# A change to a kernel

A Trainium2 kernel in raw Bass. Each change is traced through the code before it is run; then its result is given, and at the end why.

## The inputs

From the reference program:

~~~python
D_MODEL = 1024
BATCH = 1
SEQ = 512
DEPTH = 2
N_MIXERS = 2
N_NSA_LAYERS = (DEPTH + N_MIXERS - 1) // N_MIXERS
N_DIFF_LAYERS = DEPTH // N_MIXERS
REL_BUCKETS = 32
REL_MAX_DIST = 128
N_BIAS_MAPS = 16
NSA_HEADS = 16
NSA_GROUPS = 4
NSA_HPG = NSA_HEADS // NSA_GROUPS
NSA_HEAD_DIM = D_MODEL // NSA_HEADS
NSA_WIDTH = NSA_HEADS * NSA_HEAD_DIM
NSA_KV = NSA_GROUPS * NSA_HEAD_DIM
CMP_BLOCK = 32
CMP_STRIDE = 16
CMP_HIDDEN = 2 * NSA_HEAD_DIM
SEL_BLOCK = 64
SEL_TOPK = 8
WINDOW = 512
NSA_QBLOCK = 64
NSA_SPLIT_SIZES = [NSA_WIDTH] + [NSA_KV] * 6 + [3 * NSA_HEADS, NSA_WIDTH]
NSA_IN = sum(NSA_SPLIT_SIZES)
DIFF_HEADS = 8
DIFF_HALF = D_MODEL // (2 * DIFF_HEADS)
DIFF_VDIM = 2 * DIFF_HALF
DIFF_WIDTH = DIFF_HEADS * DIFF_VDIM
DIFF_IN = 4 * DIFF_WIDTH
DIFF_QBLOCK = 128
NEG = -1e30
BIG = 1e9
EPS = 1e-6
N_A_LAYERS = DEPTH // 2
N_B_LAYERS = DEPTH - N_A_LAYERS
HEAD_DIM = 64
RWKV_HEADS = D_MODEL // HEAD_DIM
DECAY_LORA = 64
AAA_LORA = 64
GATE_LORA = 160
def setup_inputs(seed=0):
    out = dict(first_inputs(seed))
    for name, value in second_inputs(seed + 1).items():
        if name != "x":
            out[name + "_2"] = value
    return out
def setup_inputs(seed=0):
    import zlib
    import numpy as np
    out = dict(_drawn_inputs(seed))
    spreads = {}
    factors = {'w_decay1_2': 8.0, 'w_decay2_2': 8.0, 'gn_b_2': 5.724, 'sinks_2': 8.0, 'conv_b_2': 5.84}
    for name, (base, spread) in spreads.items():
        noise = np.random.default_rng([zlib.crc32(name.encode()), seed]).standard_normal(out[name].shape)
        drawn = base * np.exp(spread * noise) if base else spread * noise
        out[name] = __import__('jax').numpy.asarray(drawn.astype(out[name].dtype))
    for name, factor in factors.items():
        out[name] = (out[name] * factor).astype(out[name].dtype)
    return out
~~~

## The kernel

This version passes the check below. Parts that the changes do not touch are left out, as marked.

~~~python
from contextlib import ExitStack
import numpy as np
import concourse.bass as bass
from concourse import mybir
ALU = mybir.AluOpType
ACT = mybir.ActivationFunctionType
AX = mybir.AxisListType.X
F32 = mybir.dt.float32
BF16 = mybir.dt.bfloat16
F32R = mybir.dt.float32r
P = 128
T = 512
NT = T // P
D = 1024
KD = D // P
NEG = -1e30
EPS = 1e-6
HEADS, GROUPS, HPG, DH = 16, 4, 4, 64
# ... lines 19 to 21 left out
NCP = 32
# ... lines 23 to 28 left out
RH = 16
GN_EPS = 64e-5
DECAY_SCALE = float(np.exp(-0.5))
BLK = 32
CH = 64
NCH = T // CH
# ... lines 35 to 52 left out
C_HEADROWS = C_SCAN + CH
C_WINDOW = C_HEADROWS + RH
# ... lines 55 to 62 left out
    chunk, at = r // CH, r % CH
# ... lines 64 to 67 left out
    for at in (14, 46):
# ... lines 69 to 73 left out
V_B = 128
# ... lines 75 to 78 left out
class Env:
# ... lines 80 to 89 left out
        self.ps = ctx.enter_context(nc.psum_tensor("ps", [P, 8, 512], F32))
        self.at = 0
# ... lines 92 to 100 left out
        self.const = self.take(N_CONST)
        self.vec = self.take(N_VEC)
        self.post_g_at = self.at
        self.post_g = self.take(D)
# ... lines 105 to 109 left out
        self.small_at = self.at
# ... lines 111 to 113 left out
        self.proj_ready = self.sem("proj_ready")
        self.proj_taken = self.sem("proj_taken")
# ... lines 116 to 152 left out
    def take(self, *shape, at=None):
        n = int(np.prod(shape))
        if at is None:
            at = self.at
            self.at += n + -n % 8
        assert at + n <= self.words, (at + n, self.words)
        self.buffers += 1
        v = self.nc.alloc_sbuf_tensor_at(f"buffer{self.buffers}", [P, n], F32, offset=self.arena_base + 4 * at)[:]
        if len(shape) == 2:
            v = v.rearrange("p (a b) -> p a b", a=shape[0])
        if len(shape) == 3:
            v = v.rearrange("p (a b c) -> p a b c", a=shape[0], b=shape[1])
        return v
    def take_r(self, name, a, b, at=None):
        if at is None:
            at = self.at
            self.at += a * b
        assert at + a * b <= self.words, (at + a * b, self.words)
        return self.nc.alloc_sbuf_tensor_at(name, [P, a, b], F32R, offset=self.arena_base + 4 * at)[:]
    def load(self, src, split=True):
# ... lines 173 to 179 left out
        for ld, (n, col) in self.gain_of.items():
# ... lines 181 to 203 left out
    def fetch(self, sp, ld):
        src, k, n, _, _ = self.loads[ld]
# ... lines 206 to 257 left out
def project_features(env, pe, ld, rhs, g, cols=P, ready=None, tokens=slice(0, T), bank=None, between=None, lows=None):
# ... lines 259 to 278 left out
        mm = nc.tensor.matmul(out, lo[:, k, :], rhs[0][:, k, tokens], start=False, stop=(k == KD - 1))
# ... lines 280 to 282 left out
def project_tokens(env, pe, lds, lhs, g, kd=KD, elsewhere=0, turns=None, ready=None, ending=None, low_banks=None, places=(4, 5, 6, 7), free=None):
# ... lines 284 to 360 left out
def load_tokens(env, w, c0, n, kd=KD):
# ... lines 362 to 370 left out
def load_features(env, w, c0, n, cols=P):
# ... lines 372 to 381 left out
        self.env = env
# ... lines 383 to 390 left out
class Setup(Stage):
# ... lines 392 to 394 left out
        at = env.area + KD * T + 2 * GROUPS * T
# ... lines 396 to 411 left out
        env, io, nc = self.env, self.env.io, self.env.nc
# ... lines 413 to 417 left out
    def load_vectors(self, sp):
# ... lines 419 to 424 left out
        vec = lambda a: a.rearrange("(k p) -> k p", p=P)
# ... lines 426 to 441 left out
        env, nc = self.env, self.env.nc
# ... lines 443 to 449 left out
        env, nc = self.env, self.env.nc
# ... lines 451 to 478 left out
        env, nc = self.env, self.env.nc
# ... lines 480 to 487 left out
        env, nc = self.env, self.env.nc
# ... lines 489 to 495 left out
class Renorm:
    def __init__(self, env, g_row, u):
        self.env, self.g_row, self.u = env, g_row, u
# ... lines 499 to 507 left out
        env = self.env
        if self.g_row is not None:
            pool.dma_start(env.next_g, self.g_row.partition_broadcast(P)).then_inc(env.next_g_arrived, 16)
    def square(self, act, step, i):
        env, nc = self.env, self.env.nc
        step(nc.scalar.activation(env.uT[:, :, i * P:(i + 1) * P], env.x[:, i, :].rearrange("p (k t) -> p k t", t=P),
                                  ACT.Square, accum_out=self.ssq[:, i:i + 1]))
        nc.scalar.activation(self.rms[:, i:i + 1], self.ssq[:, i:i + 1], ACT.Sqrt, scale=1.0 / D,
                             bias=env.eps).then_inc(env.rms_ready, 1)
    def gain(self, dve, i):
        env, nc = self.env, self.env.nc
# ... lines 519 to 521 left out
    def scale(self, dve, i):
        env, nc = self.env, self.env.nc
# ... lines 524 to 530 left out
    def unit(self, act, i):
        act.wait_ge(self.env.rstd_ready, self.n + i + 1)
        self.env.nc.scalar.activation(self.un[:, i, :], (self.env.x if self.g_row is None else self.un)[:, i, :], ACT.Copy,
                                      scale=self.rstd[:, i:i + 1]).then_inc(self.env.un_ready, 1)
    def turn(self, pe, i):
        env, nc = self.env, self.env.nc
# ... lines 537 to 544 left out
        env, nc = self.env, self.env.nc
# ... lines 546 to 548 left out
    def low(self, dve, i):
        env, nc = self.env, self.env.nc
        if len(self.u) == 2:
            dve.wait_ge(env.uhi_ready, self.hi_n + i + 1)
            nc.vector.tensor_tensor(self.u[1][:, :, i * P:(i + 1) * P], self.turned(i),
                                    self.u[0][:, :, i * P:(i + 1) * P].bitcast(F32),
                                    ALU.subtract).then_inc(env.uT_ready, 1)
# ... lines 556 to 559 left out
class Norm(Stage):
# ... lines 561 to 567 left out
    def scalar(self, act, step):
        env, norm = self.env, self.norm
        act.wait_ge(self.setup.rows_zeroed, 1)
        env.nc.scalar.activation(env.sqrt_junk, env.eps, ACT.Sqrt)
        def square(i):
            act.wait_ge(self.setup.x_arrived[min(i, 2)], 16)
            norm.square(act, step, i)
# ... lines 575 to 595 left out
class Output(Stage):
    def __init__(self, env, w_out, g_row, oT, o=None, z=None, kd=KD, following=None, before=None, rows=None):
# ... lines 598 to 600 left out
        self.before = before
# ... lines 602 to 624 left out
        env, nc = self.env, self.env.nc
# ... lines 626 to 639 left out
        env = self.env
# ... lines 641 to 650 left out
        project_tokens(env, pe, self.lds, self.oT, self.g0, self.kd, elsewhere=elsewhere, turns=turns, ready=ready,
                       ending=ending, low_banks=low_banks)
# ... lines 653 to 669 left out
    def scalar(self, act, step):
        env, nc = self.env, self.env.nc
# ... lines 672 to 682 left out
        def square(i):
            act.wait_ge(env.proj_ready, self.g0 + 2 * i + 2)
            step(nc.scalar.activation(self.y[:, i, :].rearrange("p (b n) -> p b n", b=2),
                                      env.ps[:, 2 * i:2 * i + 2, :], ACT.Square, accum_out=self.ssq[:, i:i + 1]))
            nc.scalar.activation(self.rms[:, i:i + 1], self.ssq[:, i:i + 1], ACT.Sqrt, scale=1.0 / D,
                                 bias=env.eps).then_inc(env.yrms_ready, 1)
# ... lines 689 to 736 left out
        env = self.env
# ... lines 738 to 757 left out
        env, nc = self.env, self.env.nc
# ... lines 759 to 810 left out
    def low(self, dve, k):
        env = self.env
        dve.wait_ge(env.oT_hi_ready, self.ot0 + k + 1)
        env.nc.vector.tensor_tensor(self.oT[1][:, k, :], self.turned(k), self.oT[0][:, k, :].bitcast(F32),
                                    ALU.subtract).then_inc((env.oT_even_ready, env.oT_odd_ready)[k % 2], 1)
class NsaProject(Stage):
# ... lines 817 to 827 left out
        at = D + 6 * width
# ... lines 829 to 831 left out
        env, nc = self.env, self.env.nc
# ... lines 833 to 844 left out
        project_features(env, pe, ld, u, g, cols=3 * HEADS, bank=self.m.GATE_BANK)
# ... lines 846 to 858 left out
    def scalar(self, act, step):
        env, nc, m = self.env, self.env.nc, self.m
# ... lines 861 to 865 left out
        for j, (ld, g) in enumerate(self.kvc):
# ... lines 867 to 869 left out
            for half in range(2):
                src = env.bank(g)[64 * half:64 * half + 64, :].rearrange("p (c r two) -> p two r c", r=8, two=2)
# ... lines 872 to 893 left out
class NsaCompressed(Stage):
# ... lines 895 to 912 left out
        self.hid_ready = env.sem("hid_ready")
# ... lines 914 to 926 left out
    def tensor(self, pe):
        env, nc, m = self.env, self.env.nc, self.m
# ... lines 929 to 933 left out
        def hidden(kv):
            src = (m.kcT, m.vcT)[kv]
# ... lines 936 to 1022 left out
        env, nc, m = self.env, self.env.nc, self.m
        def split(k):
            env.split_hi(act, self.z[min(k, KD - 1)][0] + max(k - KD + 1, 0))
        def take(k):
            act.wait_ge(env.proj_ready, self.z[k][1] + 1)
            nc.scalar.activation(m.z[:, k, :], env.ps[:, k % 2, :], ACT.Silu).then_inc(env.proj_taken, 1)
# ... lines 1029 to 1059 left out
    def vector(self, dve, step):
        env, nc, m = self.env, self.env.nc, self.m
        col = lambda n: m.cstat[:, n, :].rearrange("p (s h) -> p s h", s=2)
        heads = lambda x: x.rearrange("p s (h c) -> p s h c", c=NCP)
        wide = lambda c: c.unsqueeze(3).to_broadcast([P, 2, HEADS // 2, NCP])
        pc = heads(m.pc)
        def take(i):
            dve.wait_ge(self.bias_ready, i + 1)
            if i >= 2:
                dve.wait_ge(self.p_ready, i - 1)
            nc.vector.tensor_copy(m.sc[:, i % 2, :, :], env.ps[:, 6, :].rearrange("p (s c) -> p s c", s=2)).then_inc(self.bias_taken, 1)
            dve.wait_ge(self.bias_taken, i + 1)
            dve.wait_ge(self.s_ready, i + 1)
            for odd in range(2):
                part = m.sc[:, i % 2, :, :].rearrange("p s (h two c) -> p s h two c", two=2, c=NCP)[:, :, :, odd, :]
                add = nc.vector.tensor_tensor(part, env.ps[:, 7 - 5 * odd, 0:256].rearrange("p (s h c) -> p s h c", s=2, c=NCP),
                                              part, ALU.add)
            add.then_inc(self.s_taken, 1)
            dve.wait_ge(self.s_taken, i + 1)
# ... lines 1079 to 1086 left out
        for kv in range(2):
            dve.wait_ge(self.hid_ready, kv + 1)
# ... lines 1089 to 1098 left out
        for i in range(NT):
# ... lines 1100 to 1102 left out
            nc.vector.tensor_tensor(sc, sc, wide(col(0)), ALU.subtract).then_inc(self.shifted, 1)
# ... lines 1104 to 1111 left out
            nc.vector.tensor_tensor(pc, pc, wide(col(2)), ALU.mult).then_inc(self.p_scaled, 1)
# ... lines 1113 to 1129 left out
class PairAttend(Attend):
# ... lines 1131 to 1144 left out
    def invert(self, dve, u):
        at = self.slot(u, 0)
        dve.wait_ge(self.p_ready, 2 * u + 2)
        self.env.nc.vector.reciprocal(self.m.scale[:, at:at + 2], self.m.psum[:, at:at + 2]).then_inc(self.inverse_ready, 1)
class NsaAttend(PairAttend):
# ... lines 1150 to 1164 left out
        env, nc, m = self.env, self.env.nc, self.m
# ... lines 1166 to 1199 left out
        for step in range(n_pairs + self.AHEAD + 1):
# ... lines 1201 to 1206 left out
    def scalar(self, act, step):
        env, nc, m = self.env, self.env.nc, self.m
# ... lines 1209 to 1214 left out
        def copy(u):
            n = P * (self.pairs[u][1] + 1)
            act.wait_ge(self.pT_ready, 2 * u + 2)
            if u >= 2:
                act.wait_ge(self.pv_done, u - 1)
            nc.scalar.activation(m.pT[u % 2][:, 1, 0:n], env.ps[:, 5, 0:n], ACT.Copy).then_inc(self.act_copied, 1)
# ... lines 1221 to 1239 left out
    def gpsimd(self, pool, step):
        nc, m = self.env.nc, self.m
        def scale(u):
# ... lines 1243 to 1254 left out
        def low(k):
            pool.wait_ge(self.hi_ready, k + 1)
            nc.gpsimd.tensor_tensor(m.o_lo[:, k, :], m.oT[:, k, :], m.o_hi[:, k, :].bitcast(F32),
                                    ALU.subtract).then_inc(self.lo_ready, 1)
# ... lines 1259 to 1267 left out
    def vector(self, dve, step):
        env, nc, m = self.env, self.env.nc, self.m
# ... lines 1270 to 1279 left out
        def copy(u):
            n = P * (self.pairs[u][1] + 1)
            dve.wait_ge(self.pT_ready, 2 * u + 1)
            if u >= 2:
                dve.wait_ge(self.pv_done, u - 1)
            nc.vector.tensor_copy(m.pT[u % 2][:, 0, 0:n], env.ps[:, 4, 0:n]).then_inc(self.pT_copied, 1)
        def take(k):
            dve.wait_ge(self.pv_done, self.per * (k + 1))
            o = m.oT[:, k, :]
            nc.vector.tensor_tensor(o, env.ps[:, 6 + k % 2, :], o, ALU.add).then_inc(self.o_taken, 1)
# ... lines 1290 to 1306 left out
        nc.vector.tensor_tensor(m.o_lo[:, last, :], o, m.o_hi[:, last, :].bitcast(F32),
                                ALU.subtract).then_inc(self.lo_ready_last, 1)
# ... lines 1309 to 1312 left out
        at = env.area
        def take(*shape):
            nonlocal at
            v = env.take(*shape, at=at)
            at += int(np.prod(shape))
            return v
# ... lines 1319 to 1327 left out
        at = lo_at
# ... lines 1329 to 1334 left out
        self.hid = strips[:, 13, :]
# ... lines 1336 to 1348 left out
        self.nmax, self.psum, self.scale = small(8), small(8), small(8)
# ... lines 1350 to 1356 left out
    def __init__(self, env, at=None):
        self.env, self.at = env, env.area if at is None else at
# ... lines 1359 to 1365 left out
        take = Area(env)
# ... lines 1367 to 1380 left out
class DiffProject(Stage):
# ... lines 1382 to 1402 left out
        env, u = self.env, self.m.u
# ... lines 1404 to 1415 left out
    def scalar(self, act, step):
        env, nc, m = self.env, self.env.nc, self.m
        env.split_hi(act, self.k[0][0])
        for j, (ld, g) in enumerate(self.k):
            env.split_hi(act, ld + 1)
            act.wait_ge(env.proj_ready, g + 1)
            nc.scalar.activation(m.kT[:, j, :], env.bank(g), ACT.Copy).then_inc(env.proj_taken, 1)
        for k, (ld, g) in enumerate(self.z):
            env.split_hi(act, ld + 1)
            act.wait_ge(env.proj_ready, g + 1)
# ... lines 1426 to 1430 left out
        for n in range(2 * NT):
            act.wait_ge(env.proj_ready, g + n + 1)
            nc.scalar.activation(m.v[:, n // 2, 512 * (n % 2):512 * (n % 2) + 512], env.ps[:, n, :],
                                 ACT.Copy).then_inc(env.proj_taken, 1)
        for j, (ld, g) in enumerate(self.q):
            env.split_hi(act, min(ld + 1, self.q[-1][0]))
            act.wait_ge(env.proj_ready, g + 1)
            nc.scalar.activation(m.qT[:, j, :], env.ps[:, self.q_bank(j), :], ACT.Copy,
                                 scale=DH ** -0.5).then_inc(env.proj_taken, 1)
# ... lines 1440 to 1454 left out
class DiffAttend(Attend):
# ... lines 1456 to 1476 left out
        env, nc, m = self.env, self.env.nc, self.m
# ... lines 1478 to 1485 left out
        env, nc, m = self.env, self.env.nc, self.m
# ... lines 1487 to 1507 left out
        for step in range(n_units + self.AHEAD + 1):
# ... lines 1509 to 1516 left out
    def scalar(self, act, step):
        env, nc, m = self.env, self.env.nc, self.m
# ... lines 1519 to 1526 left out
        def copy(u):
            n = P * (self.units[u][0] + 1)
            act.wait_ge(self.pT_ready, u + 1)
            if u >= 2:
                act.wait_ge(self.pv_done, u - 1)
            nc.scalar.activation(m.pT[:, u % 2, 0:n], env.ps[:, 4 + u % 2, 0:n], ACT.Copy).then_inc(self.pT_copied, 1)
        def square(b):
            act.wait_ge(self.o_taken, b + 1)
            if b >= 2:
                act.wait_ge(self.ms_ready, b - 1)
            nc.scalar.activation(m.sq[:, b % 2, :], self.four(b), ACT.Square).then_inc(self.squared, 1)
# ... lines 1538 to 1557 left out
    def vector(self, dve, step):
        env, nc, m = self.env, self.env.nc, self.m
        n_units = len(self.units)
        c2 = (1.0 - LAMBDA_INIT) ** 2
        heads = lambda x: x.rearrange("p (h d) -> p h d", d=P)
# ... lines 1563 to 1583 left out
        def take(b):
            dve.wait_ge(self.pv_done, 4 * b + 4)
            inv = m.inv[:, 8 * (b % 2):8 * (b % 2) + 8].rearrange("p (u two) -> p u two", two=2)[:, :, 0:1]
            nc.vector.tensor_tensor(heads(self.four(b)), heads(env.ps[:, 6 + b % 2, :]), inv.to_broadcast([P, 4, P]),
                                    ALU.mult).then_inc(self.o_taken, 1)
# ... lines 1589 to 1628 left out
class FfnUp(Stage):
# ... lines 1630 to 1647 left out
        env, nc = self.env, self.env.nc
        for n, ld in enumerate(self.lds):
            project_features(env, pe, ld, self.m.u, self.g0 + n, tokens=LATE if n < 3 else slice(0, T))
    def col(self, which, half, j):
        at = V_CONV + 176 * self.layer + 44 * which + FT * half + j
        return self.env.vec[:, at:at + 1]
    def gpsimd(self, pool, step):
        self.env.split_lo(pool, self.lds[-1] + 3)
    def scalar(self, act, step):
        env, nc, m = self.env, self.env.nc, self.m
# ... lines 1658 to 1666 left out
        for j in range(FT):
            for half in range(2):
# ... lines 1669 to 1671 left out
                act.wait_ge(env.proj_ready, g + 1)
                if j >= 2:
                    act.wait_ge(self.product_ready, self.tiles_before + j - 1)
                nc.scalar.activation(m.conv[:, 2 * (j % 2) + half, :], env.bank(g), ACT.Identity,
                                     scale=self.col(2, half, j), bias=self.col(3, half, j)).then_inc(self.scaled, 1)
# ... lines 1677 to 1684 left out
    def vector(self, dve, step):
        env, nc, m = self.env, self.env.nc, self.m
# ... lines 1687 to 1691 left out
        def act_lo(j):
            dve.wait_ge(self.act_hi_ready, self.tiles_before + j + 1)
            nc.vector.tensor_tensor(m.act[1][:, j, :], m.gelu[:, j % 2, :], m.act[0][:, j, :].bitcast(F32),
                                    ALU.subtract).then_inc(self.act_done, 1)
# ... lines 1696 to 1713 left out
        at = env.area
# ... lines 1715 to 1717 left out
        take = Area(env, env.big_at)
# ... lines 1719 to 1722 left out
        take = Area(env)
# ... lines 1724 to 1729 left out
        self.nmax, self.psum, self.scale = take(8), take(8), take(8)
class KvProject(Stage):
# ... lines 1732 to 1743 left out
        env = self.env
        for ld, g in self.keys:
            project_features(env, pe, ld, self.m.u, g, tokens=LATE)
        project_tokens(env, pe, self.values[0], self.m.u, self.values[1], elsewhere=len(self.keys))
# ... lines 1748 to 1751 left out
    def scalar(self, act, step):
        env, nc, m = self.env, self.env.nc, self.m
        env.split_hi(act, self.keys[0][0])
        for j, (ld, g) in enumerate(self.keys):
            env.split_hi(act, ld + 1)
            act.wait_ge(env.proj_ready, g + 1)
# ... lines 1758 to 1764 left out
        for i in range(NT):
            act.wait_ge(env.proj_ready, g + i + 1)
            nc.scalar.activation(m.v[:, i, :], env.ps[:, 4 + i, 0:256], ACT.Copy).then_inc(env.proj_taken, 1)
class SwaProject(Stage):
# ... lines 1769 to 1784 left out
        env = self.env
# ... lines 1786 to 1792 left out
    def scalar(self, act, step):
        env, nc = self.env, self.env.nc
        env.split_hi(act, self.q[0][0])
        for j, (ld, g) in enumerate(self.q):
# ... lines 1797 to 1801 left out
            act.wait_ge(env.proj_ready, g + 1)
            nc.scalar.activation(self.m.q[:, j, :], env.ps[:, self.q_bank(j), :], ACT.Copy,
                                 scale=DH ** -0.5).then_inc(env.proj_taken, 1)
# ... lines 1805 to 1810 left out
class SwaAttend(PairAttend):
# ... lines 1812 to 1840 left out
        n, at = self.width(u) + 1, self.slot(u, st)
# ... lines 1842 to 1846 left out
        env, nc, m = self.env, self.env.nc, self.m
# ... lines 1848 to 1870 left out
        for step in range(n_pairs + self.AHEAD + 1):
# ... lines 1872 to 1879 left out
    def pT(self, u):
        n = self.width(u)
        src = self.env.ps[:, 4 + u % 2, :].rearrange("p (s t) -> p s t", s=2)[:, :, 0:n]
        return self.m.pT[:, u % 2, :, 0:n], src
    def scalar(self, act, step):
        env, nc, m = self.env, self.env.nc, self.m
        n_pairs = len(self.pairs)
        def copy(u):
            act.wait_ge(self.pT_ready, u + 1)
            if u >= 2:
                act.wait_ge(self.pv_done, u - 1)
            dst, src = self.pT(u)
            nc.scalar.activation(dst, src, ACT.Copy).then_inc(self.act_copied, 1)
# ... lines 1893 to 1906 left out
    def gpsimd(self, pool, step):
# ... lines 1908 to 1915 left out
        def scale(u):
            pool.wait_ge(self.inverse_ready, u + 1)
            for st in range(2):
                at = self.slot(u, st)
                p = m.p[:, at, 0:self.width(u)]
                nc.gpsimd.tensor_scalar(p, p, m.scale[:, at:at + 1], one, ALU.mult, ALU.mult).then_inc(self.p_scaled, 1)
# ... lines 1922 to 1928 left out
    def vector(self, dve, step):
        env, nc, m = self.env, self.env.nc, self.m
# ... lines 1931 to 1940 left out
        def copy(u):
            dve.wait_ge(self.pT_ready, u + 1)
            if u >= 2:
                dve.wait_ge(self.pv_done, u - 1)
            dst, src = self.pT(u)
            nc.vector.tensor_copy(dst, src).then_inc(self.pT_copied, 1)
        def low(k):
            dve.wait_ge(self.hi_ready, k + 1)
            nc.vector.tensor_tensor(m.u[1][:, k, :], env.ps[:, 6 + k % 2, :], m.u[0][:, k, :].bitcast(F32),
                                    ALU.subtract).then_inc(self.lo_ready, 1)
# ... lines 1951 to 1962 left out
class RwkvMemory:
    def __init__(self, env):
        slot = lambda n: env.area + n * KD * T
        take = Area(env)
# ... lines 1967 to 1971 left out
        take.at = slot(6)
# ... lines 1973 to 1975 left out
        self.hid = [env.take_r("lora_hi", 1, T, at=hid_at), env.take_r("lora_lo", 1, T, at=hid_at + T)]
        self.sg = take(2, T)
        self.hid_raw = self.sg[:, 0, :]
        s0, s2, s3, s4 = [env.take_r(name, KD, T, at=slot(n)) for name, n in
                          (("mix_k_hi", 0), ("mix_k_lo", 2), ("mix_g_lo", 3), ("mix_g_hi", 4))]
        turned, big = env.take_r("mix_r_hi", KD, T, at=env.uT_at), env.take_r("mix_v_lo", KD, T, at=env.big_at)
        u_at = [slot(4) - 2 * KD, slot(3) - 4 * KD]
        self.u = [env.take_r(name, KD, T + 2, at=at) for name, at in zip(("lora_u_hi", "lora_u_lo"), u_at)]
        self.before_u = [u[:, :, 0:2].bitcast(F32) for u in self.u]
# ... lines 1985 to 1991 stand in the diff
        self.z = self.decay
        core = Area(env, env.uT_at)
        self.ring = []
        for n in range(2):
            at = core if n == 0 else Area(env, env.part_at)
            ring = {"A": at(8, P), "K": at(8, P), "tok": at(2, 4, P)}
# ... lines 1998 to 2002 left out
        self.squares = core(2, 512)
        assert core.at <= env.uT_at + 2 * KD * T, core.at
        self.outer = env.take(256, at=env.small_at)
        flat = lambda at: env.take(BLK, BLK, at=at)
        self.blkA, self.blkXT = flat(env.post_g_at), flat(env.pair_at)
# ... lines 2008 to 2011 left out
        self.rk = [env.take(2, T, at=env.post_g_at), env.take(2, T, at=env.pair_at)]
        self.bonus_rows = env.take(T, at=slot(6))
        take = Area(env, env.stat_at + 64)
        self.coef = take(KD, NCH)
        self.bonus = take(NT, RH)
# ... lines 2017 to 2023 stand in the diff
        self.o = self.kk.rearrange("p k (i f) -> p i k f", i=NT)
class RwkvProject(Stage):
    K, G = 0, 1
    MIX = [2, 5, 3, 0]
    MIXED_V, MIXED_R = 2, 3
    R, V = 2, 3
    WEIGHT, SPREAD, GROW, SHRINK, NORM, GATE, MIXED, BLOCKS, KEEPS = 2, 3, 4, 5, 4, 5, 5, 6, 7
    V_PLACES = [(2, 3, 0, 1), (4, 5, 6, 7)]
    def __init__(self, env, m, core):
# ... lines 2033 to 2040 left out
        self.lora_g = env.group()
# ... lines 2042 to 2044 left out
        env.gains_issued = 2
# ... lines 2046 to 2050 left out
        for n, ld in enumerate(self.g1):
            env.release(ld, env.proj_ready, self.gate_group(n) + 1)
        env.release(self.second, env.proj_ready, env.groups)
        self.r = load_features(env, w[0], 0, D)
        self.v = [load_tokens(env, w[2], 512 * half, 512) for half in range(2)]
        core.v_groups = [g for _, g in self.v]
        core.load_gate()
        s = env.sem
        self.u_low = s("u_low_ready")
# ... lines 2060 to 2065 stand in the diff
        self.grow_ready, self.shrink_ready = s("decay_grow_ready"), s("decay_shrink_ready")
        self.grow_taken, self.shrink_taken = s("decay_grow_taken"), s("decay_shrink_taken")
        self.weight_ready, self.weight_taken = s("k_weight_ready"), s("k_weight_taken")
        self.turned_b = s("b_ready")
# ... lines 2070 to 2073 left out
    def mix_weights(self, pool, step):
        env, tt = self.env, self.env.nc.gpsimd.tensor_tensor
        plain, late = [env.whole(ld) for ld in self.lora_lds]
        mu = lambda n: env.vec[:, V_MU + 8 * n:V_MU + 8 * n + KD].unsqueeze(2).to_broadcast([P, KD, 64])
        for before in self.m.before_u:
# ... lines 2079 to 2084 left out
        tt(plain, plain, late, ALU.subtract).then_inc(env.gained, 1)
    def high_u(self, act, i):
        env = self.env
        act.wait_ge(env.un_turned, self.norm.n + i + 1)
        env.nc.scalar.activation(self.m.u[0][:, :, 2 + i * P:2 + (i + 1) * P], self.norm.turned(i), ACT.Copy).then_inc(env.uhi_ready, 1)
    def low_u(self, dve, i):
        env, (hi, lo), tok = self.env, self.m.u, slice(2 + i * P, 2 + (i + 1) * P)
        dve.wait_ge(env.uhi_ready, self.uhi_n + i + 1)
        env.nc.vector.tensor_tensor(lo[:, :, tok], self.norm.turned(i), hi[:, :, tok].bitcast(F32),
                                    ALU.subtract).then_inc(self.u_low, 1)
    def lora(self, pe, tokens, late):
        env, nc, (u_hi, u_lo) = self.env, self.env.nc, self.m.u
        hi, lo = env.parts(self.lora_lds[late])
        src = slice(2 + tokens.start - late, 2 + tokens.stop - late)
        out = env.bank(self.lora_g)[:, tokens]
        env.wait_hi(pe, self.lora_lds[late])
        for k in range(KD):
            nc.tensor.matmul(out, hi[:, k, :], u_hi[:, k, src], start=(not late and k == 0), stop=False)
            nc.tensor.matmul(out, hi[:, k, :], u_lo[:, k, src], start=False, stop=False)
        env.wait_lo(pe, self.lora_lds[late])
# ... lines 2105 to 2110 stand in the diff
        mixed = lambda n: lambda k: pe.wait_ge(self.mix_ready, KD * n + k + 1)
        env.wait_bank(pe, self.lora_g)
        pe.wait_ge(self.u_low, 2)
        self.lora(pe, EARLY, False)
# ... lines 2115 to 2117 left out
        self.lora(pe, LATE, True).then_inc(env.proj_ready, 1)
        (ld0, g0), (ld1, g1) = self.k[:2]
        (hi0, lo0), (hi1, lo1) = env.parts(ld0), env.parts(ld1)
        u_hi, u_lo = m.mixes[self.K]
# ... lines 2122 to 2125 left out
        for k in range(KD):
            mixed(self.K)(k)
# ... lines 2128 to 2133 left out
            mm(env.bank(g1), hi1[:, k, :], u_lo[:, k, :], start=False, stop=False)
        last.then_inc(env.proj_ready, 1)
        env.wait_lo(pe, ld1)
        for k in range(KD):
# ... lines 2138 to 2150 stand in the diff
            if k >= 2:
                pe.wait_ge(env.proj_taken, self.second_group(k - 2, 1) + 1)
            cols = slice(k * P, (k + 1) * P)
            for w, x, first, last in ((hi, hid_hi, True, False), (hi, hid_lo, False, False), (lo, hid_hi, False, True)):
                for which, rows in enumerate((slice(0, 64), slice(64, P))):
                    done = mm(env.ps[:, 2 * (k % 2) + which, :], w[rows, 0, cols], x[rows, :], start=first, stop=last)
                    if last:
                        done.then_inc(env.proj_ready, 1)
        def gate_highs(n):
            w, (x_hi, x_lo) = env.parts(self.g1[n])[0], m.mixes[self.G]
# ... lines 2161 to 2167 left out
        def gate_lows(n):
            w, x_hi = env.parts(self.g1[n])[1], m.mixes[self.G][0]
# ... lines 2170 to 2172 left out
            done.then_inc(env.proj_ready, 1)
        gate_highs(0)
        env.wait_hi(pe, self.second)
        env.wait_lo(pe, self.second)
        pe.wait_ge(self.hid_ready, 2)
        pe.wait_ge(env.proj_taken, self.k[-1][1] + 1)
# ... lines 2179 to 2189 stand in the diff
        second(6)
        second(7)
        def spread(k):
            if k == 0:
# ... lines 2194 to 2238 left out
    def difference(self, dve, norm, i):
        env, xx = self.env, self.m.xx
# ... lines 2241 to 2244 left out
        return env.nc.vector.tensor_tensor(xx[:, :, t0:t1], env.uT[:, :, t0 - 1:t1 - 1], env.uT[:, :, t0:t1], ALU.subtract)
    def vector(self, dve, step):
        env, nc, m = self.env, self.env.nc, self.m
        v = nc.vector
        def mix(n, k):
            at = V_MU + 8 * self.MIX[n] + k
            if n < self.MIXED_V and KD * n + k >= 2:
                dve.wait_ge(self.mix_ready, KD * n + k - 1)
            dst = env.ps[:, self.MIXED + k % 2, :] if n < self.MIXED_V else (m.mixed_v if n == self.MIXED_V else m.xx)[:, k, :]
            v.scalar_tensor_tensor(dst, m.xx[:, k, :], env.vec[:, at:at + 1], env.uT[:, k, :], ALU.mult,
                                   ALU.add).then_inc(self.mixed, 1)
        def low(n, k):
            dve.wait_ge(self.mix_hi_ready, KD * n + k + 1)
# ... lines 2258 to 2278 stand in the diff
        chunks = lambda x: x.rearrange("p (c t) -> p c t", c=NCH)
        def sums(k):
            d = chunks(m.decay[:, k, :])
            dve.wait_ge(env.proj_taken, self.second_group(k, 0) + 1)
            step(v.tensor_reduce(m.mids[:, k, :], d[:, :, 0:CH // 2], AX, ALU.add))
            step(v.tensor_tensor(d[:, :, 0], d[:, :, 0], m.mids[:, k, :], ALU.subtract))
# ... lines 2285 to 2288 left out
        dve.wait_ge(self.ss_ready, KD)
        step(v.tensor_scalar(m.norms[0:48], env.ps[0:48, self.NORM, :], 1e-24, None, ALU.max))
        v.reciprocal(m.norms[0:48], m.norms[0:48]).then_inc(self.inv_ready, 1)
        dve.wait_ge(env.proj_ready, self.gate_group(1) + 1)
# ... lines 2293 to 2296 left out
        v.tensor_tensor(rows, m.norms[32:48], rows.bitcast(F32), ALU.subtract).then_inc(self.norm_split, 1)
# ... lines 2298 to 2335 left out
        env, nc, m = self.env, self.env.nc, self.m
# ... lines 2337 to 2343 left out
        env.split_lo(pool, later[-1])
    def scalar(self, act, step):
        env, nc, m = self.env, self.env.nc, self.m
        col = lambda n, k: env.vec[:, V_B + 8 * n + k:V_B + 8 * n + k + 1]
# ... lines 2348 to 2354 stand in the diff
            g = entry[1]
# ... lines 2356 to 2364 stand in the diff
            high(self.K, k)
        env.split_hi(act, self.k[1][0])
        high(self.K, 3)
        act.wait_ge(env.proj_ready, self.lora_g + 1)
        hid = env.bank(self.lora_g)
        step(nc.scalar.activation(m.hid_raw[0:64], hid[0:64, :], ACT.Tanh))
        copy(m.hid_raw[64:P], hid[64:P, :]).then_inc(env.proj_taken, 1)
        high(self.K, 4)
        act.wait_ge(env.proj_taken, self.lora_g + 1)
        copy(m.hid[0][:, 0, :], m.hid_raw).then_inc(self.hid_ready, 1)
        high(self.K, 5)
        copy(env.ps[:, self.KEEPS, :].rearrange("p (c t) -> p c t", c=NCH),
             env.const[:, C_SCAN:C_SCAN + CH].unsqueeze(1).to_broadcast([P, NCH, CH]))
        env.split_hi(act, self.k[2][0])
        high(self.K, 6)
        high(self.K, 7)
        ahead = [ld for ld, _ in self.k] + [self.g1[0], self.second]
        for j, entry in enumerate(self.k):
# ... lines 2383 to 2392 stand in the diff
                g = self.second_group(k, which)
                act.wait_ge(env.proj_ready, g + 1)
                nc.scalar.activation(dst[:, k, :], env.ps[:, 2 * (k % 2) + which, :], ACT.Sigmoid,
                                     bias=col(which, k)).then_inc(env.proj_taken, 1)
        def gate(n, rows):
            act.wait_ge(env.proj_ready, self.gate_group(n) + 1)
            nc.scalar.activation(m.sg[0:rows, n, :], env.ps[0:rows, self.GATE + n, :], ACT.Sigmoid).then_inc(env.proj_taken, 1)
        second(0)
        second(1)
        act.wait_ge(self.hid_ready, 2)
# ... lines 2403 to 2410 left out
        act.wait_ge(self.ss_ready, KD)
# ... lines 2412 to 2414 left out
        copy(m.norm_rows[0:48, 0, :], m.norms[0:48]).then_inc(self.norm_ready, 1)
        def take_blocks(n):
            act.wait_ge(self.core.blocks_ready, n + 1)
            self.core.take_blocks(copy, n, 0, env.ps[:, self.BLOCKS, :]).then_inc(self.core.blocks_act, 1)
            if n >= NT:
                self.core.take_blocks(copy, n, 1, env.ps[:, self.BLOCKS + 1, :]).then_inc(self.core.blocks_dve, 1)
        later = [ld for ld, _ in self.r] + self.v[0][0]
        env.split_hi(act, later[2])
        for k, (ld, g) in enumerate(self.r):
# ... lines 2424 to 2430 left out
            nc.scalar.activation(env.ps[:, self.GROW, :], m.decay[:, k, :], ACT.Exp, scale=DECAY_SCALE).then_inc(self.grow_ready, 1)
            if k:
                act.wait_ge(self.shrink_taken, k)
            nc.scalar.activation(env.ps[:, self.SHRINK, :], m.decay[:, k, :], ACT.Exp,
                                 scale=-DECAY_SCALE).then_inc(self.shrink_ready, 1)
            nc.scalar.activation(m.coef[:, k, :], m.mids[:, k, :], ACT.Exp, scale=-DECAY_SCALE)
            nc.scalar.activation(m.epos[:, k, :], m.mids[:, k, :], ACT.Exp, scale=DECAY_SCALE).then_inc(self.coef_ready, 1)
            act.wait_ge(env.proj_ready, g + 1)
            copy(m.r[:, k, :], env.ps[:, k % 2, :]).then_inc(env.proj_taken, 1)
# ... lines 2440 to 2442 left out
        def take_v(half):
            for i in range(NT):
                act.wait_ge(env.proj_ready, self.v[half][1] + i + 1)
                copy(m.v[:, i, 512 * half:512 * half + 512], env.ps[:, self.V_PLACES[half][i], :]).then_inc(env.proj_taken, 1)
# ... lines 2447 to 2463 left out
class RwkvCore(Stage):
# ... lines 2465 to 2503 left out
        self.at, self.num, count = {}, {}, {"A": 0, "D": 0}
# ... lines 2505 to 2510 left out
        env, g2 = self.env, self.env.io["g2_2"][0]
# ... lines 2512 to 2518 left out
        at = 2 * (self.at[key] % 4)
# ... lines 2520 to 2559 left out
    def tensor(self, pe):
        env, nc, m = self.env, self.env.nc, self.m
        mmul = nc.tensor.matmul
        for index, (name, n) in enumerate(self.order):
# ... lines 2564 to 2605 left out
            elif name == "Y":
                self.wait_taken(pe, "G1", n)
                pe.wait_ge(self.inv_arrived[n % 2], 96 * (n // 2 + 1))
                for e in range(8):
                    for p in range(2):
                        src, dst = slice(64 * p, 64 * p + 32), slice(64 * p + 32, 64 * p + 64)
                        mm = mmul(ps[dst, p, e * BLK:(e + 1) * BLK], ring["A"][src, e, CH + BLK:CH + 2 * BLK], ring["X1"][src, e, :],
                                  start=True, stop=True)
            elif name == "OFF":
                self.wait_taken(pe, "Y", n)
                for e in range(8):
                    for p in range(2):
                        src, dst = slice(64 * p + 32, 64 * p + 64), slice(64 * p, 64 * p + 32)
# ... lines 2619 to 2671 left out
    def scalar(self, act, step):
        env, nc, m = self.env, self.env.nc, self.m
        copy = lambda dst, src: nc.scalar.activation(dst, src, ACT.Copy)
        def square(n):
            self.wait_taken(act, "T", n)
            if n >= 2:
                act.wait_ge(self.var_ready, n - 1)
            c, _, _, ks = self.place(n)
            nc.scalar.activation(m.squares[:, n % 2, :].rearrange("p (k f) -> p k f", f=P), m.o[:, c, ks, :],
                                 ACT.Square).then_inc(self.squared, 1)
# ... lines 2682 to 2739 left out
    def vector(self, dve, step):
        env, nc, m = self.env, self.env.nc, self.m
# ... lines 2742 to 2761 left out
        def scale(n):
# ... lines 2763 to 2827 left out
    def gpsimd(self, pool, step):
        m = self.m
        pool.wait_ge(self.env.proj_ready, self.v_groups[1] + NT)
# ... lines 2831 to 2844 left out
        for c in range(NT):
            self.wait_ready(pool, "y", NT + c)
            added = m.v[:, c, :]
            heads = added.rearrange("p (h d) -> p h d", d=DH)
            tt(heads, heads, m.bonus[:, c, :].unsqueeze(2).to_broadcast([P, RH, DH]), ALU.mult).then_inc(self.bonus_added, 1)
# ... lines 2850 to 2897 left out
def end_stage(env, eng, s, goes_on=False):
# ... lines 2899 to 2903 left out
        env = Env(nc, ctx, io)
# ... lines 2905 to 2951 left out
        for stage, after in zip(stages, stages[1:]):
# ... lines 2953 to 3025 left out
~~~

## The check

Each version is built for the chip and then run in the instruction-level simulator with its race detector on. The run must end, and the outputs must be finite and agree with the reference within bounds. A version can fail by a data race, a semaphore race, a deadlock, NaN or inf, wrong values, a read of memory that it has not written, or a refusal by the build. The simulator fills memory that was never written with NaN and refuses most reads of bytes that still belong to an earlier tile. The race detector takes semaphore waits and drains, with what follows from them, as order. Queue order serves between TensorE's matmuls and transposes, except in the row-tile case below; on another engine it does not order a compute instruction's write after an earlier compute instruction's read, whatever the distance. It also counts as data races, when nothing orders them, two engines on one PSUM bank and 32-partition quadrant, reads included; two matmuls from different row tiles of one tiling mode into one bank and quadrant; and two Pool instructions in which different Q7 cores both read or both write the same 16 partitions, the cores being counted from each operand's start partition. A wait on an engine's compute instruction covers its earlier compute instructions. Most reads of SBUF or PSUM bytes last written under another tensor's name are refused, padding included.

## Change 1, to the kernel above

~~~diff
--- before.py
+++ after.py
@@ -1985,7 +1985,8 @@
         self.mixes = [[s0, s2], [s4, s3], [turned, s4], [turned, big]]
         self.mixed_v = env.big.rearrange("p (k t) -> p k t", k=KD)
         self.oT = [env.take_r("rwkv_o_hi", KD, T, at=env.uT_at), env.take_r("rwkv_o_lo", KD, T, at=slot(2))]
-        self.kk_squares = [env.post_g[:, 0:T], env.post_g[:, T:2 * T]]
+        self.kk_squares = [env.take_r(name, 1, T, at=env.post_g_at + at) for name, at in (("squares_hi", 0), ("squares_lo", T))]
+        self.squares_raw = self.sg[:, 1, :]
         self.head_rows = env.take_r("head_rows", RH, DH, at=env.post_g_at)
         self.norms = env.pair_tmp[:, 0, :]
         self.norm_rows = env.take_r("norm_rows", 1, T, at=env.pair_at + T)
@@ -2017,7 +2018,8 @@
         self.epos = take(KD, NCH)
         take = Area(env, env.stat_at + 256)
         self.keep, self.head_r_k = take(KD), take(KD * (RH + 2))
-        self.mids = take(KD, NCH)
+        self.mids, self.k_k_squared = take(KD, NCH), take(KD)
+        self.window = env.take_r("head_window", 1, 64, at=env.small_at + 224)[:, :, 0:62]
         self.mean, self.var, self.grstd = take(2, 8), take(2, 8), take(2, 8)
         assert take.at <= env.stat_at + 256 + 5 * DH
         self.gate = self.k
@@ -2060,6 +2062,7 @@
         self.mixed, self.mix_hi_ready, self.mix_ready = s("mixed"), s("mix_hi_ready"), s("mix_ready")
         self.hid_ready = s("lora_hid_ready")
         self.sq_ready, self.ss_ready, self.inv_ready = s("kk_sq_ready"), s("kk_ss_ready"), s("kk_inv_ready")
+        self.sq_raw = s("kk_sq_raw")
         self.norm_ready, self.norm_split = s("kk_norm_ready"), s("kk_norm_split")
         self.spread, self.kk_ready = s("norm_spread"), s("kk_ready")
         self.sums_ready, self.coef_ready = s("decay_sums_ready"), s("decay_coef_ready")
@@ -2105,6 +2108,10 @@
         for k in range(KD):
             mm = nc.tensor.matmul(out, lo[:, k, :], u_hi[:, k, src], start=False, stop=(late and k == KD - 1))
         return mm
+    def mixed_count(self, n, k):
+        if n < self.MIXED_V:
+            return KD * n + k + 1
+        return 2 * KD + 4 * (k // 2) + 2 * (n - self.MIXED_V) + k % 2 + 1
     def tensor(self, pe):
         env, nc, m = self.env, self.env.nc, self.m
         mm = nc.tensor.matmul
@@ -2138,13 +2145,15 @@
             last = mm(env.bank(g1), lo1[:, k, :], u_hi[:, k, :], start=False, stop=(k == KD - 1))
         last.then_inc(env.proj_ready, 1)
         def squares(k):
-            pe.wait_ge(self.sq_ready, k + 1)
-            at = C_WINDOW + 14 - 2 * k
-            mm(env.ps[0:48, self.NORM, :], env.const[:, at:at + 48], m.kk_squares[k % 2], start=(k == 0),
-               stop=(k == KD - 1)).then_inc(self.ss_ready, 1)
+            pe.wait_ge(self.sq_ready, 2 * k + 2)
+            heads, out = m.window[:, 0, 14 - 2 * k:62 - 2 * k], env.ps[0:48, self.NORM, :]
+            mm(out, heads, m.kk_squares[0][:, 0, :], start=(k == 0), stop=False)
+            mm(out, heads, m.kk_squares[1][:, 0, :], start=False, stop=(k == KD - 1)).then_inc(self.ss_ready, 1)
         for j in range(2, KD):
             project_features(env, pe, self.k[j][0], m.mixes[self.K], self.k[j][1])
-            squares(j - 2)
+            if j == 2:
+                squares(0)
+            squares(j - 1)
         hid_hi, hid_lo = [h[:, 0, :] for h in m.hid]
         hi, lo = env.parts(self.second)
         def second(k):
@@ -2179,11 +2188,10 @@
         second(0)
         second(1)
         gate_lows(0)
-        squares(KD - 2)
+        squares(KD - 1)
         second(2)
         second(3)
         gate_highs(1)
-        squares(KD - 1)
         second(4)
         second(5)
         gate_lows(1)
@@ -2258,21 +2266,38 @@
             src = env.ps[:, self.MIXED + k % 2, :] if n < self.R else (m.xx if n == self.R else m.mixed_v)[:, k, :]
             v.tensor_tensor(m.mixes[n][1][:, k, :], src, m.mixes[n][0][:, k, :].bitcast(F32),
                             ALU.subtract).then_inc(self.mix_ready, 1)
-        for n in (self.K, self.G):
-            for k in range(KD):
-                mix(n, k)
-                if k:
-                    low(n, k - 1)
-            if n == self.K:
-                dve.wait_ge(env.proj_ready, self.lora_g + 1)
-            low(n, KD - 1)
-            if n == self.K:
-                dve.wait_ge(self.hid_ready, 1)
-                v.tensor_tensor(m.hid[1][:, 0, :], m.hid_raw, m.hid[0][:, 0, :].bitcast(F32),
-                                ALU.subtract).then_inc(self.hid_ready, 1)
-        for n in (self.MIXED_V, self.MIXED_R):
-            for k in range(KD):
-                mix(n, k)
+        def square(k):
+            dve.wait_ge(env.proj_taken, self.k[k][1] + 1)
+            if k:
+                dve.wait_ge(self.sq_ready, 2 * k)
+            v.scalar_tensor_tensor(m.squares_raw, m.k[:, k, :], m.k_k_squared[:, k:k + 1], m.k[:, k, :], ALU.mult,
+                                   ALU.mult).then_inc(self.sq_raw, 1)
+        def square_low(k):
+            dve.wait_ge(self.sq_ready, 2 * k + 1)
+            v.tensor_tensor(m.kk_squares[1][:, 0, :], m.squares_raw, m.kk_squares[0][:, 0, :].bitcast(F32),
+                            ALU.subtract).then_inc(self.sq_ready, 1)
+        step(v.tensor_tensor(m.k_k_squared, env.vec[:, V_B + 16:V_B + 24], env.vec[:, V_B + 16:V_B + 24], ALU.mult))
+        for k in range(KD):
+            mix(self.K, k)
+            if k:
+                low(self.K, k - 1)
+        dve.wait_ge(env.proj_ready, self.lora_g + 1)
+        low(self.K, KD - 1)
+        dve.wait_ge(self.hid_ready, 1)
+        v.tensor_tensor(m.hid[1][:, 0, :], m.hid_raw, m.hid[0][:, 0, :].bitcast(F32),
+                        ALU.subtract).then_inc(self.hid_ready, 1)
+        for j in range(KD):
+            pair = (2 * j % KD, 2 * j % KD + 1)
+            for n in (self.G,) if j < 4 else (self.MIXED_V, self.MIXED_R):
+                for k in pair:
+                    mix(n, k)
+            if j < 4:
+                for k in pair:
+                    low(self.G, k)
+            if j:
+                square_low(j - 1)
+            square(j)
+        square_low(KD - 1)
         step(v.memset(m.head_r_k, 0.0))
         step(v.tensor_tensor(m.head_r_k.rearrange("p (k h) -> p k h", k=KD)[:, :, 0:2], env.const[:, C_HEADSEL:C_HEADSEL + 2].unsqueeze(1).to_broadcast([P, KD, 2]),
                              env.vec[:, V_B + 32:V_B + 40].unsqueeze(2).to_broadcast([P, KD, 2]), ALU.mult))
@@ -2348,7 +2373,7 @@
         copy = lambda dst, src: nc.scalar.activation(dst, src, ACT.Copy)
         def high(n, k):
             src = n if n < self.R else (self.MIXED_R if n == self.R else self.MIXED_V)
-            act.wait_ge(self.mixed, KD * src + k + 1)
+            act.wait_ge(self.mixed, self.mixed_count(src, k))
             src = env.ps[:, self.MIXED + k % 2, :] if n < self.R else (m.xx if n == self.R else m.mixed_v)[:, k, :]
             copy(m.mixes[n][0][:, k, :], src).then_inc(self.mix_hi_ready, 1)
         def take(entry, dst, func, rows=P):
@@ -2356,9 +2381,11 @@
             act.wait_ge(env.proj_ready, g + 1)
             nc.scalar.activation(dst, env.bank(g)[0:rows, :], func).then_inc(env.proj_taken, 1)
         def square(k):
-            if k >= 2:
-                act.wait_ge(self.ss_ready, k - 1)
-            nc.scalar.activation(m.kk_squares[k % 2], m.k[:, k, :], ACT.Square, scale=col(2, k)).then_inc(self.sq_ready, 1)
+            if k:
+                act.wait_ge(self.ss_ready, k)
+            act.wait_ge(self.sq_raw, k + 1)
+            copy(m.kk_squares[0][:, 0, :], m.squares_raw).then_inc(self.sq_ready, 1)
+        copy(m.window[:, 0, :], env.const[:, C_WINDOW:C_WINDOW + 62])
         step(nc.scalar.activation(m.keep, env.vec[:, V_B + 24:V_B + 32], ACT.Copy, scale=-1.0, bias=1.0))
         env.split_hi(act, self.k[0][0])
         for k in range(3):
@@ -2383,10 +2410,11 @@
             n, k = (self.G, 2 * j) if j < 4 else (self.R, 2 * j - KD)
             high(n, k)
             high(n, k + 1)
+            if j:
+                square(j - 1)
             env.split_hi(act, ahead[j + 2])
             take(entry, m.k[:, j, :], ACT.Copy)
-            act.wait_ge(env.proj_taken, entry[1] + 1)
-            square(j)
+        square(KD - 1)
         env.split_hi(act, self.g1[1])
         def second(k):
             for which, dst in enumerate((m.decay, m.a)):
~~~

### Trace

1. The diff, in order.
   - Memory: `kk_squares` becomes two F32R tiles, `squares_hi` and `squares_lo`, at `post_g_at` and `post_g_at + T`. `squares_raw` is `sg[:, 1, :]`. `k_k_squared` adds 8 words after `mids`. `window` is F32R, 64 words at `small_at + 224`, used as 0:62.
   - Semaphore `sq_raw` is new, and `mixed_count` is new.
   - PE: `squares(k)` issues two matmuls into bank 4, rows 0:48, and waits `sq_ready >= 2k+2`. Its calls move.
   - DVE: `square` and `square_low` are added, and the G, V and R mixes run in pairs.
   - ACT: `high` waits through `mixed_count`. `square(k)` copies the raw square and is delayed by one trip. The wait on `proj_taken` goes. The window copy is added.

2. Space in the stat area: `keep` 8, `head_r_k` 8*18 = 144, `mids` 64, `k_k_squared` 8 and three of 16 give 272 words. The assertion allows 5*64 = 320.

3. Window contents. The old slice began at `C_WINDOW + 14 - 2 * k`, 48 wide. The new one is `14 - 2 * k:62 - 2 * k`, which is 14:62 at k=0 and 0:48 at k=7, inside 62. ACT writes all 62 under the name `head_window` before any square. PE waits `sq_ready >= 2`, whose first increment is ACT's copy, issued after the window copy, so the read is covered. Both matmul operands are F32R and written as F32R by ACT or DVE, and the output is F32 in PSUM.

4. Does the window collide with `outer`? `outer` is 256 words at `small_at`, and `window` spans words 224 to 287, so 32 words overlap. The window's last read is `squares(7)` in the project stage. The uses of `outer` and the full contents of the small area are on left-out lines, so this place cannot be judged further.

5. Can `sq_ready` be met by different increments? Its increments come from ACT (`copy(m.kk_squares[0]...)`) and DVE (`square_low`). For k=0: raw gives `sq_raw` 1, ACT gives `sq_ready` 1, DVE waits 1 and gives 2. For k=1, DVE `square(1)` waits `sq_ready >= 2`, ACT waits `sq_raw >= 2` and gives 3, DVE gives 4. At k=7 the values are 15 and 16. Each increment follows from the one before, so every value has one source.

6. Buffer reuse.
   - `squares_raw`: `square(k)` waits `sq_ready >= 2k`, which covers both ACT's and DVE's reads of k-1.
   - `squares_hi`: ACT waits `ss_ready >= k`, so PE has finished `squares(k-1)`; the increment sits on the second matmul and covers both.
   - `squares_lo`: DVE waits 2k+1, which follows ACT's wait on `ss_ready >= k`.
   - `sg[:, 1, :]` is rewritten by `gate(1)` after `gate_lows(1)`. PE issues that after `squares(7)`, which waited for 16, so both last readers are done.

7. The removed `act.wait_ge(env.proj_taken, entry[1] + 1)` guarded ACT's own read of `m.k`. That read is now on DVE, which waits `env.proj_taken, self.k[k][1] + 1`. `k_k_squared` goes through `step` before use and reads `V_B + 16`, the column block of the old `col(2, k)`. The product (k * c²) * k equals the former square.

8. Are the `mixed` counts right? K gives 1 to 8, G in pairs gives 9 to 16. At j=4, V0, V1, R0, R1 give 17, 18, 19, 20. The function yields V0: 16+1 = 17, V1: 18, R0: 16+2+1 = 19, R1: 20. At j=7, R7 yields 16+12+2+1+1 = 32, the last.

9. `high(R, k)` writes `mix_r_hi` over `uT[:, k, :]`. Formerly all V mixes preceded every R count. Now R0's count 19 covers V0 and R0, the last readers of `uT[:, 0]`; K and G came before. Every k has the same shape, so no later mix reads an overwritten slice.

10. In-place `xx`: R k overwrites `xx[:, k]` after V k read it. At j=4 the order is V0, V1, R0, R1, so values are right. Is that write ordered against the earlier DVE read? No wait stands between them. In the old loop V0 to V7 then R0 likewise had none, and `mix` takes its wait only for `n < self.MIXED_V`. The stated detector rule makes distance irrelevant, so the shorter gap adds no new kind of pair; the old code with the same unordered pair is stated to pass. Some risk remains here.

11. PSUM banks 5 and 6. G0 goes to bank 5 and waits `mix_ready >= 7`, that is K6's low; G1 waits 8. G2 waits 9, given by `low(G, 0)` in the previous trip, itself after ACT's `mix_hi_ready` 9. G7 waits 14, given at j=2. `gate_highs(0)` on bank 5 follows PE's `squares(6)`, so DVE has done j=7's `square_low(6)`, beyond all G work.

12. Deadlock. PE now runs project 2, squares 0, squares 1, project 3, squares 2, up to project 7, squares 6.
   - `squares(1)` needs ACT's `square(1)` at ACT trip 2, before `take(2)`. That needs `ss_ready` 1, from `squares(0)`, and `sq_raw` 2, from DVE trip 1, which needs `take(1)` and `sq_ready` 2.
   - ACT's `square(0)` at trip 1 needs `take(0)` only. DVE's `square_low(1)` follows G4 and G5, fed by ACT's highs of trip 2.
   - Middle trip 4: ACT's `high(R, 0)` needs 19, DVE needs `take(3)`, already issued; PE's `squares(3)` needs ACT's `square(3)` of this trip, before `take(4)`.
   - Last: ACT's `square(7)` after the loop needs `ss_ready` 7, from `squares(6)`, and `sq_raw` 8, from DVE's `square(7)`, which needs `take(7)`. PE's `squares(7)` stands before `second(2)`, so nothing it needs lies behind it.
   No cycle appears.

13. Accumulation in bank 4: only the k=0 high matmul has `start=True`, and the rest add, as the Trainium skill's PSUM page requires of one group. `ss_ready` still ends at 8, the count waited for by ACT and DVE.

14. Weighing. The counters, reuse and bank handover close by named waits. The riskiest new access is DVE's overwrite of `squares_raw`, closed by `dve.wait_ge(self.sq_ready, 2 * k)`. The open places are the small area around `window` and the pair of step 10, neither showing a failure on the printed lines. The forecast is a pass.

Verdict before the run: it passes the check (chance of passing: 73 in 100).

### Result

The version passed the check. It also gave the right result on a Trainium2 chip.

## Why change 1 passed

A near version deadlocked:

~~~text
DeadlockException: Deadlock detected!
simulate(): machine quiescent with 31 timeline(s) still parked — deadlock:
  core 0 I-14999: parked on SemWait { wait: SyncWait { sync_type: semaphore, id: 218, ant_name: Some("mixed"), wait_mode: sem_ge_imm, wait_value: Some(11), wait_reg: None }, receive_overhead_ns: 8 }
  core 0 I-18501: parked on SemWait { wait: SyncWait { sync_type: semaphore, id: 222, ant_name: Some("kk_sq_ready"), wait_mode: sem_ge_imm, wait_value: Some(1), wait_reg: None }, receive_overhead_ns: 7 }
[cut]
~~~

From that version to this one:

~~~diff
--- before.py
+++ after.py
@@ -2295,6 +2295,8 @@
                 for k in pair:
                     low(self.G, k)
+            if j:
+                square_low(j - 1)
             square(j)
-            square_low(j)
+        square_low(KD - 1)
         step(v.memset(m.head_r_k, 0.0))
         step(v.tensor_tensor(m.head_r_k.rearrange("p (k h) -> p k h", k=KD)[:, :, 0:2], env.const[:, C_HEADSEL:C_HEADSEL + 2].unsqueeze(1).to_broadcast([P, KD, 2]),
@@ -2409,8 +2411,8 @@
             high(n, k)
             high(n, k + 1)
+            if j:
+                square(j - 1)
             env.split_hi(act, ahead[j + 2])
             take(entry, m.k[:, j, :], ACT.Copy)
-            if j:
-                square(j - 1)
         square(KD - 1)
         env.split_hi(act, self.g1[1])
~~~

The place most easily broken is the exchange between DVE and ACT in the `for j` loops. In the near version DVE ran `square(j)` and then `square_low(j)` in one trip. At j=0, `square_low(0)` waits `sq_ready >= 1`. Only ACT's `square(0)` gives that, and ACT reaches it in trip 1, behind `high(self.G, 2)`. That call waits `mixed >= 8 + 2 + 1 = 11`, the count of mix G2, which DVE issues in trip 1, behind `square_low(0)`. Each engine waits for what stands behind the other's wait. The message shows both ends: `mixed` at 11 and `kk_sq_ready` at 1.

In this version the lines `if j:` / `square_low(j - 1)` put the low part after trip j's mixes. DVE leaves trip 0 with `square(0)`, issues G2 and G3 (11 and 12), and ACT passes its highs and runs `square(0)`; only then is `sq_ready` 1 needed.

The near diff also moves ACT's `square(j - 1)` ahead of `take`. The printed waits do not show that this move is needed for the cycle; it is not run alone.

The rule comes from the code: an engine runs its stream in order, so a wait must not stand before the instruction that its supplier needs. The simulator and the chip run both passed.

The trace in hindsight. Step 12 decided it: it traced trips 1, 2, 4 and the last and found no cycle. One phrase in it is false: `square(0)` "needs `take(0)` only". It waits `sq_raw >= 1`, and DVE's `square(0)` also stands behind the mixes and lows of G0 and G1, of which the lows need ACT's highs of trip 0; those come earlier. ACT's `square(0)` also stands behind ACT's own `high(self.G, 2)` and `high(self.G, 3)`, which need DVE's mixes of trip 1, the very link that closed the near version's cycle. Here DVE issues those mixes before `square_low(0)`, so the conclusion holds.

Step 14 ranks the `squares_raw` overwrite as riskiest, while the near run places the danger in the loop order.

Step 10 leaned partly on the old code passing. The result settles that the detector reported nothing there, without showing why. Step 4 rested on left-out lines; the pass reports no conflict between `window` and `outer`.

To carry over. When a two-engine exchange is interleaved into loops that already exchange other counts, write both streams for the first two trips and check that no wait stands before an instruction its supplier needs first.
